# A change to a kernel

A Trainium2 kernel in raw Bass. Each change is traced through the code before it is run; then its result is given, and at the end why.

## The inputs

From the reference program:

~~~python
D_MODEL = 1024
BATCH = 1
SEQ = 512
DEPTH = 1
PLE_DIM = 256
NSA_HEADS = 8
NSA_GROUPS = 2
NSA_HPG = NSA_HEADS // NSA_GROUPS
HEAD_DIM = 64
CMP_LEN = 32
CMP_STRIDE = 16
CMP_HIDDEN = 256
SEL_LEN = 64
SEL_TOP = 16
WINDOW = 512
Q_BLOCK = 128
FORCE_SCORE = 1e4
CONV_CH = 512
CONV_WIDTH = 31
D_FF = 2816
FFN_CONV_WIDTH = 3
EPS = 1e-6
NEG = -1e30
NSA_Q = NSA_HEADS * HEAD_DIM
NSA_KV = 3 * 2 * NSA_GROUPS * HEAD_DIM
NSA_GATE = 3 * NSA_HEADS
CONV_IN = 2 * CONV_CH
MERGE = 2 * D_MODEL
N_IN = NSA_Q + NSA_KV + NSA_GATE + CONV_IN + MERGE
IN_SPLITS = (NSA_Q, NSA_Q + NSA_KV, NSA_Q + NSA_KV + NSA_GATE, NSA_Q + NSA_KV + NSA_GATE + CONV_IN)
DEPTH_2 = 2
N_MIXERS = 2
N_HEADS = 16
HEAD_DIM_2 = D_MODEL // N_HEADS
CONV_WIDTH_2 = 3
D_FF_2 = 4 * D_MODEL
N_ATTN = (DEPTH_2 + 1) // 2
N_CONV = DEPTH_2 // 2
RMS_EPS = 1e-6
NEG_INF = -1e30
_drawn_inputs = setup_inputs
def setup_inputs(seed=0):
    out = dict(first_inputs(seed))
    for name, value in second_inputs(seed + 1).items():
        if name != "x":
            out[name + "_2"] = value
    return out
def setup_inputs(seed=0):
    import zlib
    import numpy as np
    out = dict(_drawn_inputs(seed))
    spreads = {}
    factors = {'cmp_pos_k': 64.0,
     'cmp_pos_v': 8.0,
     'conv_b': 2.876,
     'conv_ln_b': 5.488,
     'b_conv_out': 3.117,
     'ffn_conv_b': 2.696,
     'g_ple': 5.619}
    for name, (base, spread) in spreads.items():
        noise = np.random.default_rng([zlib.crc32(name.encode()), seed]).standard_normal(out[name].shape)
        drawn = base * np.exp(spread * noise) if base else spread * noise
        out[name] = __import__('jax').numpy.asarray(drawn.astype(out[name].dtype))
    for name, factor in factors.items():
        out[name] = (out[name] * factor).astype(out[name].dtype)
    return out
~~~

## The kernel

This version passes the check below. Parts that the changes do not touch are left out, as marked.

~~~python
from contextlib import ExitStack
import numpy as np
import concourse.bass as bass
from concourse import mybir
P = 128
S = 512
D = 1024
DC = D // P
HD = 64
NEG = -1e30
EPS = 1e-6
RAW = 2
UW = 1024
CONV_TAPS = 31
PAD = CONV_TAPS - 1
CT = 4
NC1 = 31
NCP = 32
# ... lines 19 to 29 left out
def layout_units():
    u, at = 0, {}
    def stage(name, n):
        nonlocal u
        at[name] = u
        u += n
# ... lines 36 to 43 stand in the diff
    stage("pairs", 19)
    stage("mix", 8)
    stage("w_out", 8)
    for kind, p in ffn_order(len(FF1_PARTS)):
        stage(f"ffn_{kind}{p}", 2 * FF1_PARTS[p] if kind == "up" else 8)
    stage("ple0", 10)
    stage("forget", 1)
    stage("fox", 24)
    stage("fox_out", 8)
    for kind, p in ffn_order(len(FF2_PARTS)):
        stage(f"mlp1_{kind}{p}", 8)
    stage("ple1", 10)
    stage("conv3", 24)
# ... lines 57 to 78 left out
def build(nc, x_in, p_in, weights, vectors, out):
    U = layout_units()
    with ExitStack() as ctx:
        def sb(name, shape, dt=F32, scope=ctx):
            return scope.enter_context(nc.sbuf_tensor(name, shape, dt))
        def sem(name):
            return ctx.enter_context(nc.semaphore(name))
        w_raw = sb("w_raw", [P, RAW, UW])
        w_hi = sb("w_hi", [P, 2, UW], F32R)
        w_lo = sb("w_lo", [P, 2, UW], F32R)
        X = sb("resid", [P, DC, S])
        xg_hi = sb("xg_hi", [P, DC, S], F32R)
        xg_lo = sb("xg_lo", [P, DC, S], F32R)
# ... lines 92 to 94 left out
        T = sb("tile_a", [P, 2, S])
        T2 = sb("tile_b", [P, 2, S])
        vec = sb("vec", [P, NVEC])
        ident = sb("ident", [P, P])
# ... lines 99 to 110 left out
        token = sb("token", [P, 14])
        head_sel = sb("head_sel", [P, 16])
        m1 = ExitStack()
        conv_acc = sb("conv_acc", [P, CT, S], scope=m1)
        with ExitStack() as early:
            sb("before_glu", [P, S], scope=early)
            glu = sb("glu", [P, CT, PAD + S], scope=early)
        o_hi = sb("o_hi", [P, 4, S], F32R, m1)
        sb("end_of_glu", [P, S + CT * (PAD + S) - 4 * S], scope=m1)
        o_lo = sb("o_lo", [P, 4, S], F32R, m1)
# ... lines 121 to 133 stand in the diff
            kk_lo = sb("kk_lo", [P, 2, S], F32R, att)
            vv_hi = sb("vv_hi", [P, 2, QB, P], F32R, att)
            vv_lo = sb("vv_lo", [P, 2, QB, P], F32R, att)
            kc_f = sb("kc_f", [P, NCP], scope=att)
            kc_hi = sb("kc_hi", [P, NCP], F32R, att)
            kc_lo = sb("kc_lo", [P, NCP], F32R, att)
            vc_f = sb("vc_f", [NCP, P], scope=att)
            vc_hi = sb("vc_hi", [NCP, P], F32R, att)
            vc_lo = sb("vc_lo", [NCP, P], F32R, att)
            gates = sb("gates", [P, QB, 32], scope=att)
            q_hi = sb("q_hi", [P, 2, S], F32R, att)
            q_lo = sb("q_lo", [P, 2, S], F32R, att)
            prob_c = sb("prob_c", [P, 2, QB, NCP], scope=att)
# ... lines 147 to 165 left out
        with ExitStack() as fx:
# ... lines 167 to 177 left out
            with ExitStack() as early:
                logf = sb("logf", [P, 4, S], scope=early)
            fo_hi = sb("fo_hi", [P, DC, S], F32R, fx)
            fo_lo = sb("fo_lo", [P, DC, S], F32R, fx)
            c_rows = sb("c_rows", [P, S], scope=fx)
            c_hi = sb("c_hi", [P, S], F32R, fx)
            c_head = sb("c_head", [P, 2, S], F32R, fx)
        with ExitStack() as c3:
            cy_hi = sb("cy_hi", [P, DC, S], F32R, c3)
            cy_lo = sb("cy_lo", [P, DC, S], F32R, c3)
            c3t = sb("c3t", [P, 5, S], scope=c3)
        ps = ctx.enter_context(nc.psum_tensor("ps", [P, 8, S], F32))
        w_loaded = [sem(f"w_loaded{s}") for s in range(RAW)]
        w_hi_ready = sem("w_hi_ready")
# ... lines 192 to 198 stand in the diff
            sem(f"norm_{n}") for n in ("ssq", "rms", "inverse", "diag", "broadcast", "r"))
        prep_hi, prep_lo = sem("prep_hi"), sem("prep_lo")
        post_t, post_x = sem("post_t"), sem("post_x")
        final_x = sem("final_x")
# ... lines 203 to 209 stand in the diff
        s_ln = stage_sems("ln", "sum", "mean", "cent", "sq", "acc", "var", "sd", "inv", "diag", "bc", "r", "n", "act", "hi", "lo")
        s_mix = stage_sems("mix", "a", "y", "hi", "lo")
        att_names = ("scores", "peak", "exps", "inv", "probs", "turned", "hi", "lo", "pv", "ohi", "olo")
        A1 = stage_sems("nsa", *att_names, "qhi", "qlo", "c", "cs")
        A2 = stage_sems("fox", *att_names, "qkhi", "qklo", "vs", "vturned", "vhi", "crow")
        s_fg = stage_sems("forget", "dve", "act")
        s_ffn = stage_sems("ffn", "tap", "conv", "t2", "gelu", "h", "hhi", "hlo")
        s_mlp = stage_sems("mlp", "s", "hi", "lo")
        s_ple = stage_sems("ple", "phi", "plo", "epe", "e", "sig", "g", "x")
        s_c3 = stage_sems("c3", "zz", "z2", "tap", "y", "hi", "lo")
        def vcol(name, i, n=1):
            return vec[:, ds(i + VEC[name], n)]
        def norm2_col(layer, which, i):
            return vec[:, ds(i + (VEC["norm2"] + (layer * 6 + which) * DC), 1)]
        block = ctx.enter_context(nc.Block())
        @block.sync
        def _(sp):
# ... lines 227 to 238 stand in the diff
                    load(i * RAW + s, s)
            for u in range(U["end"] // RAW * RAW, U["end"]):
                sp.wait_ge(w_ready, u - RAW + 1)
                load(u, u % RAW)
            for m in range(DC):
                sp.wait_ge(post_x, 5 * DC + m + 1)
                sp.dma_start(out[:, m:m + 1, :], X[:, m:m + 1, :]).then_inc(out_stored, 16)
            sp.wait_ge(out_stored, 16 * DC)
        @block.gpsimd
        def _(pool):
            pool.memset(ident[:], 0.0).then_inc(c_pool, 1)
# ... lines 250 to 268 left out
            def low(u, slot):
                pool.wait_ge(w_hi_ready, u + 1)
                pool.tensor_tensor(w_lo[:, slot, :], w_raw[:, slot, :], w_hi[:, slot, :].bitcast(F32),
                                   ALU.subtract).then_inc(w_ready, 1)
# ... lines 273 to 278 left out
        def _(pe):
            def three(o, w, x, wl, xl, start, stop):
                pe.matmul(o, w, x, start=start, stop=False)
                pe.matmul(o, w, xl, start=False, stop=False)
                return pe.matmul(o, wl, x, start=False, stop=stop)
            def wblock(slot, k):
                return w_hi[:, slot, k * P:(k + 1) * P], w_lo[:, slot, k * P:(k + 1) * P]
            def unit(u, slot, xh, xl, n=DC, o=None, first=0, k_ready=None, wait_bank=True, inc=True):
                if first == 0:
                    pe.wait_ge(w_ready, u + 1)
                if wait_bank:
                    pe.wait_ge(bank_free, u + 1)
                o = ps[:, slot, :] if o is None else o
                for k in range(n):
                    if k_ready is not None:
                        pe.wait_ge(k_ready[0], k_ready[1] + k + 1)
                    wh, wl = wblock(slot, first + k)
                    mm = three(o, wh, xh[:, k, :], wl, xl[:, k, :], k == 0, k == n - 1)
                return mm.then_inc(unit_done, 1) if inc else mm
            def part(u, slot, k0, k1, xh=xg_hi, xl=xg_lo):
                if k0 == 0:
                    pe.wait_ge(w_ready, u + 1)
                    pe.wait_ge(bank_free, u + 1)
                for k in range(k0, k1):
                    wh, wl = wblock(slot, k)
                    mm = three(ps[:, slot, :], wh, xh[:, k, :], wl, xl[:, k, :], k == 0, k == DC - 1)
                if k1 == DC:
                    mm.then_inc(unit_done, 1)
# ... lines 307 to 310 left out
            def norm_sums(n):
                pe.wait_ge(summed, 10 * n)
                for tb in range(QB):
                    mm = pe.matmul(ps[:, 7, tb:tb + 1], sq_sum[:, 0, tb * P:(tb + 1) * P], mean_col[:], start=True, stop=True)
                mm.then_inc(ssq_done, 1)
# ... lines 316 to 321 left out
            def first_two(u0, n, prep):
                unit(u0, u0 % 2, xg_hi, xg_lo, k_ready=(prep_lo, DC * prep))
                norm_sums(n)
                unit(u0 + 1, (u0 + 1) % 2, xg_hi, xg_lo)
                norm_spread(n)
            def rest(u0, n):
                with pe.Fori(1, n // 2) as i:
                    for j in range(2):
                        unit(i * 2 + (u0 + j), (u0 + j) % 2, xg_hi, xg_lo)
            pe.wait_ge(c_pool, 11)
            pe.wait_ge(c_dve, 4)
            pe.wait_ge(c_act, 4)
# ... lines 334 to 368 stand in the diff
            uu = U["gates"]
            unit(uu, uu % 2, xg_hi, xg_lo)
            for j in range(2):
                pe.wait_ge(bank_free, U["values"] + j + 1 + CREDIT)
                for tb in range(QB):
                    mm = pe.transpose(ps[:, 2 + j, tb * P:(tb + 1) * P], T2[:, j, tb * P:(tb + 1) * P], ident[:])
                mm.then_inc(s_kv["turned"], 1)
            pe.wait_ge(s_gate["sig"], 1)
            for tb in range(QB):
                mm = pe.transpose(ps[:, 4, tb * 32:(tb + 1) * 32], sq[0:32, 0, tb * P:(tb + 1) * P], ident[0:32, 0:32])
            mm.then_inc(s_gate["turned"], 1)
            def attention(A, q, k, v, pt, probs, h, r0, idx, branch_bank):
# ... lines 381 to 397 left out
                def turn(kb):
# ... lines 399 to 403 left out
                    for qi in range(kb, QB):
                        off = P_OFF[qi] + kb * P
                        mm = pe.transpose(ps[:, b, qi * P:(qi + 1) * P], probs[:, off:off + P], ident[:])
                    mm.then_inc(A["turned"], 1)
# ... lines 408 to 419 left out
            pe.wait_ge(s_kv["lo"], 4)
            pe.wait_ge(s_cmp["klo"], 2)
            for p in range(4):
                qp = (q_hi[:, p % 2, :], q_lo[:, p % 2, :])
                pe.wait_ge(A1["qlo"], p + 1)
                def cmp_scores(hd):
# ... lines 426 to 429 left out
                    for qi in range(QB):
# ... lines 431 to 434 left out
                        mm = pe.matmul(o, ident_r[:], cmp_mask_r[:, qi, :], start=False, stop=True)
                    mm.then_inc(A1["scores"], 1)
                def cmp_turn(hd):
# ... lines 438 to 441 left out
                    for qi in range(QB):
                        mm = pe.transpose(ps[0:NCP, b, qi * P:(qi + 1) * P], prob_c[:, hd, qi, :], ident[:])
                    mm.then_inc(A1["turned"], 1)
# ... lines 445 to 464 left out
                def two_steps(new, old, last, n):
                    ns, (_, ot, ov) = new[0], old
                    ns(0); ns(1); fill(n, 2, 5); ot(0); ot(1); ns(2); ov(0, False, last); ot(2); ns(3); fill(n, 5, 8)
                    ov(1, False, last); ot(3); ov(2, False, last); ov(3, False, last)
# ... lines 469 to 488 left out
            for tb in range(QB):
                mm = pe.matmul(ps[:, 5, tb:tb + 1], T[:, 1, tb * P:(tb + 1) * P], mean_ch[:, 0:1], start=True, stop=True)
# ... lines 491 to 517 left out
            def ple_embed(n):
                u0 = U[f"ple{n}"]
                pe.wait_ge(s_ple["plo"], n + 1)
                for half in range(2):
                    uu = u0 + half
                    pe.wait_ge(w_ready, uu + 1)
                    for m in range(4):
# ... lines 525 to 527 left out
                        for k in range(2):
                            wh, wl = wblock(uu % 2, 2 * m + k)
                            mm = three(ps[:, 2 + t % 4, :], wh, p_hi[:, k, :], wl, p_lo[:, k, :], k == 0, k == 1)
# ... lines 531 to 541 left out
            def fox_turn(p, slot):
                pe.wait_ge(A2["vs"], p + 1)
                for tb in range(QB):
                    mm = pe.transpose(ps[:, slot, tb * P:(tb + 1) * P], fv[:, 0, tb * P:(tb + 1) * P], ident[:])
# ... lines 546 to 614 left out
        def _(dve):
            def scaled(u, slot, out, n_done=None):
                dve.wait_ge(unit_done, u + 1)
                dve.tensor_tensor(out, ps[:, slot:slot + 1, :], R[:], ALU.mult).then_inc(bank_free, 1)
# ... lines 619 to 622 left out
            def low(out, x, hi, done):
                dve.tensor_tensor(out, x, hi.bitcast(F32), ALU.subtract).then_inc(done, 1)
# ... lines 625 to 628 left out
            def add_square(n, m, j):
                dve.wait_ge(squared, m + (DC * (n - 1) + 1))
                dve.wait_ge(summed, m + (10 * (n - 1) + CREDIT))
                dve.tensor_tensor(sq_sum[:], sq_sum[:], sq[:, j:j + 1, :], ALU.add).then_inc(summed, 1)
# ... lines 633 to 650 left out
            dve.memset(token[:, 0:1], 0.0).then_inc(bank_free, CREDIT)
            for n, key in enumerate(("exps", "lo", "olo", "probs")):
                for g, A in enumerate((A1, A2)):
                    dve.memset(token[:, 4 * g + n + 1:4 * g + n + 2], 0.0).then_inc(A[key], CREDIT)
            dve.memset(token[:, 9:10], 0.0).then_inc(s_mrg["sig"], CREDIT)
            norm_start(1)
            dve.memset(glu[:, :, 0:PAD], 0.0).then_inc(s_glu["gated"], 1)
            dve.wait_ge(vec_loaded, 16)
            dve.wait_ge(c_pool, 11)
            with dve.Fori(0, DC // 2) as i:
                for j in range(2):
                    m = i * 2 + j
                    add_square(1, m, j)
                    prep_low(0, m, vcol("g_mix", m))
            norm_inverse(1)
            dve.wait_ge(r_done, 1)
            u0 = U["glu"]
            with dve.Fori(0, CT) as i:
                dve.wait_ge(s_glu["gated"], i + 1)
                for j in range(2):
                    scaled(i * 2 + (u0 + j), j, T[:, j:j + 1, :])
                dve.wait_ge(s_glu["sig"], i + 1)
                dve.tensor_tensor(glu[:, ds(i, 1), PAD:PAD + S], T[:, 0:1, :], T2[:, 0:1, :], ALU.mult).then_inc(s_glu["gated"], 1)
            for j in range(4):
                uu = U["cmp_in"] + j
                dve.wait_ge(unit_done, uu + 1)
# ... lines 677 to 683 stand in the diff
                for g in range(2):
                    src = kv_dup[:, 2 * kv + g, :].rearrange("p (c s) -> p s c", s=16)
                    for half in range(2):
                        o = blk[:, kv, 8 * half:8 * half + 8, g * NC1:(g + 1) * NC1]
                        at = VEC[pos] + 8 * half
                        dve.tensor_tensor(o, src[:, 0:16:2, half:half + NC1],
                                          vec[:, at:at + 8].unsqueeze(2).to_broadcast([P, 8, NC1]), ALU.add).then_inc(s_cmp["blk"], 1)
# ... lines 691 to 728 stand in the diff
            for j in range(2):
                dve.wait_ge(s_kv["hi"], 3 + j)
                low(vv_lo[:, j], ps[:, 2 + j, :].rearrange("p (a b) -> p a b", b=P), vv_hi[:, j], s_kv["lo"])
            dve.wait_ge(s_gate["turned"], 1)
            dve.tensor_copy(gates[:], ps[:, 4, 0:QB * 32].rearrange("p (a b) -> p a b", b=32)).then_inc(s_gate["ready"], 1)
            dve.wait_ge(s_kv["lo"], 4)
            def merge_gate(p, i):
                uu, m = pair_units(p)[i], 4 * p + i
                scaled(uu, uu % 2, merge[:, m:m + 1, :])
            def peak(A, e, par, st, qi, b):
                dve.wait_ge(A["scores"], e + 1)
                dve.tensor_reduce(st[:, 0, par, qi:qi + 1], ps[:, b, 0:(qi + 1) * P], AX.X, ALU.max, negate=True).then_inc(A["peak"], 1)
# ... lines 741 to 748 left out
            def split_turned(A, e, b, pt, kb):
                dve.wait_ge(A["hi"], e + 1)
                low(pt[1][:, b, kb * P:S], ps[:, 4 + b, kb * P:S], pt[0][:, b, kb * P:S], A["lo"])
            def low_q(A, out, x, hi, done):
                dve.scalar_tensor_tensor(out, x, HD ** -0.5, hi.bitcast(F32), ALU.mult, ALU.subtract).then_inc(done, 1)
            def nsa_q(p):
                uu = pair_units(p - 1)[4] if p else U["q0"]
                if p >= 2:
                    dve.wait_ge(A1["qlo"], p - 1)
                scaled(uu, uu % 2, T[:, p % 2:p % 2 + 1, :])
# ... lines 759 to 764 stand in the diff
                def cmp_peak(hd):
                    e = e0 + 9 * hd
                    sc = ps[:, 2 + e % 2, 0:QB * NCP].rearrange("p (a b) -> p a b", b=NCP)
                    dve.wait_ge(A1["scores"], e + 1)
                    if e:
                        dve.wait_ge(A1["c"], 2 * p + hd)
                    dve.tensor_reduce(c_stat[:, 0, :], sc, AX.X, ALU.max).then_inc(A1["cs"], 1)
# ... lines 772 to 774 left out
                def cmp_normalise(hd):
# ... lines 776 to 778 left out
                    dve.tensor_reduce(c_stat[:, 1, :], prob_c[:, hd], AX.X, ALU.add).then_inc(A1["cs"], 1)
# ... lines 780 to 788 left out
                def cmp_split(hd):
                    e = e0 + 9 * hd
                    dve.wait_ge(A1["hi"], e + 1)
# ... lines 792 to 794 left out
                def mx(f, qi):
                    e, n, _ = where(f)
                    peak(A1, e + qi, n % 2, stat, qi, 2 + (e + qi) % 2)
                def nrm(f, qi):
                    e, n, col = where(f)
                    normalise(A1, e + qi, n, n % 2, stat, prob[:, n % 2, :], qi, gates[:, qi, col:col + 1])
                def lo(f, kb):
                    e = where(f)[0] + kb
                    split_turned(A1, e, e % 2, (pt_hi, pt_lo), kb)
                def out_low(hd):
                    rows = slice(hd * HD, (hd + 1) * HD)
# ... lines 806 to 812 stand in the diff
                    if n < 4:
                        merge_gate(p, n)
                    elif p < 3:
# ... lines 816 to 828 stand in the diff
            acc4 = [conv_acc[:, ct, :] for ct in range(CT)]
            dve.wait_ge(s_mrg["conv"], CT * CONV_TAPS)
            dve.wait_ge(A1["qlo"], 4)
            dve.tensor_tensor(T[:, 0, :], acc4[0], acc4[1], ALU.add).then_inc(s_ln["sum"], 1)
            for ct in (2, 3):
                dve.wait_ge(s_ln["sum"], ct - 1)
                dve.tensor_tensor(T[:, 0, :], T[:, 0, :], acc4[ct], ALU.add).then_inc(s_ln["sum"], 1)
            dve.wait_ge(s_ln["mean"], 1)
            for ct in range(CT):
                dve.tensor_tensor(acc4[ct], acc4[ct], ps[:, 4, :], ALU.subtract).then_inc(s_ln["cent"], 1)
            merge_gate(3, 3)
            for ct in range(CT):
                dve.wait_ge(s_ln["sq"], ct + 1)
                if ct == 0:
                    dve.tensor_copy(T[:, 1, :], sq[:, 0, :]).then_inc(s_ln["acc"], 1)
                else:
                    dve.wait_ge(s_ln["acc"], ct)
                    dve.tensor_tensor(T[:, 1, :], T[:, 1, :], sq[:, ct % 2, :], ALU.add).then_inc(s_ln["acc"], 1)
# ... lines 847 to 853 left out
            for ct in range(CT):
                if ct >= 2:
                    dve.wait_ge(s_ln["act"], ct - 1)
                dve.tensor_tensor(T2[:, ct % 2, :], acc4[ct], R[:, 0, :], ALU.mult).then_inc(s_ln["n"], 1)
                if ct >= 1:
                    dve.wait_ge(s_ln["hi"], ct)
                    low(xg_lo[:, ct - 1, :], acc4[ct - 1], xg_hi[:, ct - 1, :], s_ln["lo"])
            dve.wait_ge(s_ln["hi"], CT)
            low(xg_lo[:, CT - 1, :], acc4[CT - 1], xg_hi[:, CT - 1, :], s_ln["lo"])
            def mix(m, j, u, slot):
                dve.wait_ge(unit_done, u + 1)
                dve.wait_ge(s_mrg["sig"], CREDIT + 4)
                dve.tensor_tensor(T[:, j:j + 1, :], ps[:, slot:slot + 1, :], merge[:, ds(m, 1), :], ALU.mult).then_inc(s_mix["a"], 1)
                dve.scalar_tensor_tensor(T2[:, j:j + 1, :], ps[:, slot + 2:slot + 3, :], vcol("b_conv_out", m), merge[:, ds(m + DC, 1), :],
                                         ALU.add, ALU.mult).then_inc(bank_free, 1)
                dve.wait_ge(s_mix["a"], m + 1)
                dve.wait_ge(bank_free, u + (1 + CREDIT))
                dve.tensor_tensor(T[:, j:j + 1, :], T[:, j:j + 1, :], T2[:, j:j + 1, :], ALU.add).then_inc(s_mix["y"], 1)
                dve.wait_ge(s_mix["hi"], m + 1)
# ... lines 873 to 875 left out
            def add_to(dst, m, u, slot):
                dve.wait_ge(unit_done, u + 1)
                dve.wait_ge(bank_free, u + CREDIT)
                dve.tensor_tensor(dst[:, ds(m, 1), :], dst[:, ds(m, 1), :], ps[:, slot:slot + 1, :], ALU.add).then_inc(bank_free, 1)
# ... lines 880 to 890 left out
            for kind, p in ffn_order(len(FF1_PARTS)):
                u0 = U[f"ffn_{kind}{p}"]
                base = sum(FF1_PARTS[:p])
                if kind == "up":
                    with dve.Fori(0, FF1_PARTS[p]) as m:
                        for j in range(2):
# ... lines 897 to 902 left out
                            dve.wait_ge(bank_free, uu + (1 + CREDIT))
                            dve.scalar_tensor_tensor(y[:, :, 1:S], t[:, :, 0:S - 1], vcol("ffn_w", tile + 44), y[:, :, 1:S],
                                                     ALU.mult, ALU.add).then_inc(s_ffn["tap"], 1)
                            dve.wait_ge(s_ffn["tap"], done + 1)
                            dve.scalar_tensor_tensor(y[:, :, 2:S], t[:, :, 0:S - 2], vcol("ffn_w", tile), y[:, :, 2:S],
                                                     ALU.mult, ALU.add).then_inc(s_ffn["conv"], 1)
                        dve.wait_ge(s_ffn["gelu"], m + (base + 1))
                        dve.wait_ge(s_ffn["conv"], m * 2 + (2 * base + 2))
# ... lines 911 to 922 left out
            def ple_gate(n, norm_n, dst, last):
                dve.wait_ge(s_ple["e"], DC * (n + 1))
                dve.memset(token[:, 10 + n:11 + n], 0.0).then_inc(bank_free, 2)
# ... lines 926 to 928 left out
                def body(m, j, u, slot):
                    scaled(u, slot, T[:, j:j + 1, :])
                    dve.wait_ge(s_ple["sig"], m + (DC * n + 1))
                    if dst is X:
                        dve.tensor_tensor(T[:, j:j + 1, :], E[:, ds(m, 1), :], T2[:, j:j + 1, :], ALU.mult).then_inc(s_ple["g"], 1)
                        dve.wait_ge(s_ple["g"], m + 1)
                        dve.tensor_tensor(X[:, ds(m, 1), :], X[:, ds(m, 1), :], T[:, j:j + 1, :], ALU.add).then_inc(s_ple["x"], 1)
# ... lines 936 to 994 left out
            def fox_pair(p, par, more):
                nxt, npar = p + 1, 1 - par
                e0, n0 = p * 8, p * 2
                def mx(hd, qi):
                    peak(A2, e0 + (4 * hd + qi), hd, fstat, qi, 2 + qi % 2)
                def nrm(hd, qi):
                    normalise(A2, e0 + (4 * hd + qi), n0 + hd, hd, fstat, fprob[:, hd, :], qi)
                def lo(hd, kb):
                    split_turned(A2, e0 + (4 * hd + kb), kb % 2, (fpt_hi, fpt_lo), kb)
# ... lines 1004 to 1051 left out
            def mlp(k):
                for kind, p in ffn_order(len(FF2_PARTS)):
                    u0 = U[f"mlp{k + 1}_{kind}{p}"]
                    if kind == "up":
                        def body(m, j, u, slot, base=32 * k + 8 * p, p=p):
                            t, s = T[:, j:j + 1, :], T2[:, j:j + 1, :]
                            scaled(u, slot, t)
                            dve.wait_ge(bank_free, u + (1 + CREDIT))
                            dve.scalar_tensor_tensor(s, t, 0.0, t, ALU.max, ALU.mult).then_inc(s_mlp["s"], 1)
                            dve.wait_ge(s_mlp["hi"], m + (base + 1))
# ... lines 1062 to 1064 left out
                    elif p == 0:
                        def body(m, j, u, slot):
                            dve.wait_ge(unit_done, u + 1)
                            dve.tensor_copy(M[:, ds(m, 1), :], ps[:, slot:slot + 1, :]).then_inc(bank_free, 1)
# ... lines 1069 to 1082 left out
            with dve.Fori(0, DC // 2) as i:
                for jm in range(2):
# ... lines 1085 to 1088 left out
                    dve.wait_ge(bank_free, i * 6 + (u0 + 3 * jm + 3 + CREDIT))
# ... lines 1090 to 1092 left out
                    dve.scalar_tensor_tensor(y[:, :, 1:S], z[:, :, 0:S - 1], vcol("conv3_w", m + DC), y[:, :, 1:S],
                                             ALU.mult, ALU.add).then_inc(s_c3["tap"], 1)
                    dve.wait_ge(s_c3["tap"], m * 2 + 1)
                    dve.scalar_tensor_tensor(y[:, :, 2:S], z[:, :, 0:S - 2], vcol("conv3_w", m), y[:, :, 2:S],
                                             ALU.mult, ALU.add).then_inc(s_c3["tap"], 1)
                    dve.wait_ge(s_c3["tap"], m * 2 + 2)
                    dve.tensor_tensor(c3t[:, 1:2, :], c3t[:, 0:1, :], y, ALU.mult).then_inc(s_c3["y"], 1)
                    dve.wait_ge(s_c3["hi"], m + 1)
# ... lines 1101 to 1110 left out
        def _(act):
            def copy_hi(out, x, done, scale=1.0):
                act.activation(out, x, ACT.Copy, scale=scale).then_inc(done, 1)
            def high(u, slot, loads):
                act.wait_ge(w_loaded[slot], loads)
                act.activation(w_hi[:, slot, :], w_raw[:, slot, :], ACT.Copy).then_inc(w_hi_ready, 1)
# ... lines 1117 to 1119 left out
            def splits(u0, n):
                for u in range(u0, u0 + n):
                    split(u, u % 2)
# ... lines 1123 to 1135 left out
            def taken(u):
                act.wait_ge(bank_free, u + (1 + CREDIT))
            def square(n, src, m, j):
                act.wait_ge(summed, m + (10 * (n - 1) + 1))
                act.activation(sq[:, j:j + 1, :], src[:, ds(m, 1), :], ACT.Square).then_inc(squared, 1)
            def prep_high(m, g):
                act.activation(xg_hi[:, ds(m, 1), :], X[:, ds(m, 1), :], ACT.Copy, scale=g).then_inc(prep_hi, 1)
# ... lines 1143 to 1147 left out
                act.activation(R[:, 0, :], ps[:, 7, :], ACT.Copy).then_inc(r_done, 1)
            def norm(n, u0=None):
                norm_root(n)
                if u0 is not None:
                    split(u0, u0 % 2)
                norm_copy(n)
# ... lines 1154 to 1170 stand in the diff
            act.activation(cmp_mask_r[:], cmask[:], ACT.Copy).then_inc(c_act, 1)
            act.activation(ones_r[:], ones[:], ACT.Copy).then_inc(c_act, 1)
            norm(1, U["glu"])
            def glu_gate(m, j, u, slot):
                if j == 1:
                    taken(u)
                    act.activation(T2[:, 0:1, :], T[:, 1:2, :], ACT.Sigmoid).then_inc(s_glu["sig"], 1)
            units(U["glu"], 8, glu_gate, begun=True)
            splits(U["cmp_in"], 4)
# ... lines 1180 to 1199 stand in the diff
            act.activation(sq[:, 0, :], T[:, 0, :], ACT.Sigmoid).then_inc(s_gate["sig"], 1)
            for j in range(2):
                act.wait_ge(s_kv["turned"], j + 1)
                copy_hi(vv_hi[:, j], ps[:, 2 + j, :].rearrange("p (a b) -> p a b", b=P), s_kv["hi"])
            def exps(A, e, par, st, pr, qi, b):
                act.wait_ge(A["peak"], e + 1)
                act.activation(pr[:, P_OFF[qi]:P_OFF[qi] + (qi + 1) * P], ps[:, b, 0:(qi + 1) * P], ACT.Exp,
                               bias=st[:, 0, par, qi:qi + 1], accum_out=st[:, 1, par, qi:qi + 1]).then_inc(A["exps"], 1)
            def turned_hi(A, e, b, pt, kb):
                act.wait_ge(A["turned"], e + 1)
                copy_hi(pt[:, b, kb * P:S], ps[:, 4 + b, kb * P:S], A["hi"])
# ... lines 1211 to 1216 left out
            for p in range(4):
# ... lines 1218 to 1222 left out
                def cmp_hi(hd):
                    e = e0 + 9 * hd
                    act.wait_ge(A1["turned"], e + 1)
# ... lines 1226 to 1231 left out
                def hi(f, kb):
# ... lines 1233 to 1241 left out
                def two_steps(new, old, n):
                    ex(new, 0); ex(new, 1); hi(old, 0); hi(old, 1); ex(new, 2); hi(old, 2); ex(new, 3)
                    if n < 4:
                        gate_done(n)
                    elif p < 3:
                        nsa_q(p + 1)
                    hi(old, 3)
# ... lines 1249 to 1259 left out
            def merge_sigmoid(m):
                tiles = merge[:, m:m + 4, :]
                act.activation(tiles, tiles, ACT.Sigmoid).then_inc(s_mrg["sig"], 1)
# ... lines 1263 to 1265 left out
            for ct in range(CT):
                act.wait_ge(s_ln["cent"], ct + 1)
                if ct >= 2:
                    act.wait_ge(s_ln["acc"], ct - 1)
                act.activation(sq[:, ct % 2, :], conv_acc[:, ct, :], ACT.Square).then_inc(s_ln["sq"], 1)
# ... lines 1271 to 1275 left out
            for ct in range(CT):
                act.wait_ge(s_ln["n"], ct + 1)
                act.activation(conv_acc[:, ct, :], T2[:, ct % 2, :], ACT.Silu, bias=vcol("ln_b", ct), scale=vcol("ln_g", ct)).then_inc(s_ln["act"], 1)
                act.wait_ge(s_ln["act"], ct + 1)
# ... lines 1280 to 1296 left out
            act.dma_start(p_raw[:], p_in[0]).then_inc(p_loaded, 16)
# ... lines 1298 to 1379 left out
            def fox_pair(p, par, more):
# ... lines 1381 to 1384 left out
                def hi(hd, kb):
# ... lines 1386 to 1442 left out
            def conv3_pair(i, begun=0):
                u0 = U["conv3"]
                for jm in range(2):
# ... lines 1446 to 1450 left out
                    act.activation(c3t[:, 4:5, :], c3t[:, 3:4, :], ACT.Copy, scale=vcol("conv3_w", m + 2 * DC)).then_inc(s_c3["z2"], 1)
# ... lines 1452 to 1463 left out
def _pack(w, rows=None, cols=None):
    w = w if cols is None else w[:, cols]
    k, n = w.shape
    return w.reshape(k // P, P, n // P, P).transpose(2, 1, 0, 3).reshape(n // P, P, k)
def _full(t):
    return np.concatenate([t, np.zeros((*t.shape[:-1], UW - t.shape[-1]), t.dtype)], -1) if t.shape[-1] < UW else t
def _weights(a):
    U = layout_units()
    f = np.float32
    w_in = a["w_in"][0]
    nq, kv0 = 512, 512
    gates0, conv0 = kv0 + 768, kv0 + 768 + 24
    merge0 = conv0 + 1024
    out = []
    def add(stage, t):
        assert len(out) == U[stage], stage
        out.extend(_full(t))
    def inter(*ts):
        return np.stack(ts, 1).reshape(-1, *ts[0].shape[1:])
    add("glu", inter(_pack(w_in[:, conv0:conv0 + 512]), _pack(w_in[:, conv0 + 512:conv0 + 1024])))
    dup = [w_in[:, kv0 + i * P + g * HD:kv0 + i * P + (g + 1) * HD] for i in range(2) for g in range(2)]
# ... lines 1485 to 1494 stand in the diff
    add("gates", _pack(gate))
    heads = np.concatenate([np.arange(g * 256 + p * HD, g * 256 + (p + 1) * HD) for p in range(4) for g in range(2)])
    q, merge = _pack(w_in[:, heads]), _pack(w_in[:, merge0:])
    add("q0", q[:1])
    add("pairs", np.concatenate([np.stack([merge[4 * p], merge[4 * p + 1], *q[p + 1:p + 2], merge[4 * p + 2], merge[4 * p + 3]])
                                 for p in range(4)]))
    add("mix", np.concatenate([_pack(a["w_o_nsa"][0][heads]), _pack(a["w_conv_out"][0])], -1))
    add("w_out", _pack(a["w_out"][0]))
    up, down = a["w_up"][0], a["w_down"][0]
    for kind, p in ffn_order(len(FF1_PARTS)):
        r = slice(P * sum(FF1_PARTS[:p]), P * sum(FF1_PARTS[:p + 1]))
        add(f"ffn_{kind}{p}", inter(_pack(up[:, :22 * P][:, r]), _pack(up[:, 22 * P:][:, r])) if kind == "up" else _pack(down[r]))
# ... lines 1507 to 1562 left out
~~~

## The check

Each version is built for the chip and then run in the instruction-level simulator with its race detector on. The run must end, and the outputs must be finite and agree with the reference within bounds. A version can fail by a data race, a semaphore race, a deadlock, NaN or inf, wrong values, a read of memory that it has not written, or a refusal by the build. The simulator fills memory that was never written with NaN and refuses most reads of bytes that still belong to an earlier tile.

## Change 1, to the kernel above

~~~diff
--- before.py
+++ after.py
@@ -36,8 +36,8 @@
     stage("glu", 8)
     stage("cmp_in", 4)
     stage("cmp_hidden", 8)
+    stage("keys", 2)
     stage("cmp_out", 1)
-    stage("keys", 2)
     stage("values", 2)
     stage("gates", 1)
     stage("q0", 1)
@@ -121,13 +121,13 @@
         with ExitStack() as early:
             cmask = sb("cmask", [P, QB, NCP], scope=early)
             causal = sb("causal", [P, P], scope=early)
+            hid = sb("hid", [2 * NC1, 2, 2 * P], scope=early)
+            hid_hi = sb("hid_hi", [P, 2, 2, 2 * NC1], F32R, early)
+            hid_lo = sb("hid_lo", [P, 2, 2, 2 * NC1], F32R, early)
             kv_dup = sb("kv_dup", [P, 4, S], scope=early)
             blk = sb("blk", [P, 2, 16, 2 * NC1], scope=early)
             blk_hi = sb("blk_hi", [P, 2, 16, 2 * NC1], F32R, early)
             blk_lo = sb("blk_lo", [P, 2, 16, 2 * NC1], F32R, early)
-            hid = sb("hid", [P, 2, 2, 2 * NC1], scope=early)
-            hid_hi = sb("hid_hi", [P, 2, 2, 2 * NC1], F32R, early)
-            hid_lo = sb("hid_lo", [P, 2, 2, 2 * NC1], F32R, early)
         merge = sb("merge", [P, 16, S], scope=m1)
         with ExitStack() as att:
             kk_hi = sb("kk_hi", [P, 2, S], F32R, att)
@@ -192,7 +192,8 @@
         w_ready = sem("w_ready")
         unit_done = sem("unit_done")
         bank_free = sem("bank_free")
-        x_loaded, vec_loaded, p_loaded, out_stored = (sem(n) for n in ("x_loaded", "vec_loaded", "p_loaded", "out_stored"))
+        vec_loaded, p_loaded, out_stored = (sem(n) for n in ("vec_loaded", "p_loaded", "out_stored"))
+        x_loaded = [sem(f"x_loaded{c}") for c in range(DC // 2)]
         c_pool, c_dve, c_act = sem("const_pool"), sem("const_dve"), sem("const_act")
         squared, summed = sem("squared"), sem("summed")
         ssq_done, rms_done, inv_done, diag_done, bcast_done, r_done = (
@@ -203,7 +204,7 @@
         def stage_sems(stage, *names):
             return {n: sem(f"{stage}_{n}") for n in names}
         s_glu = stage_sems("glu", "sig", "gated")
-        s_cmp = stage_sems("cmp", "dup", "blk", "hi", "lo", "gelu", "ghi", "glo", "out", "khi", "klo")
+        s_cmp = stage_sems("cmp", "dup", "blk", "hi", "lo", "gelu", "turned", "ghi", "glo", "out", "khi", "klo")
         s_kv = stage_sems("kv", "hi", "lo", "turned")
         s_gate = stage_sems("gate", "sig", "turned", "ready")
         s_mrg = stage_sems("merge", "sig", "conv")
@@ -227,12 +228,15 @@
             def load(u, slot):
                 sp.dma_start(w_raw[:, slot:slot + 1, :].rearrange("p a n -> p (a n)"),
                              weights[ds(u, 1)].rearrange("a p n -> (a p) n")).then_inc(w_loaded[slot], 16)
-            sp.dma_start(X[:, 0:1, :], x_in[:, 0:1, :]).then_inc(x_loaded, 16)
+            def load_x(c):
+                sp.dma_start(X[:, 2 * c:2 * c + 2, :], x_in[:, 2 * c:2 * c + 2, :]).then_inc(x_loaded[c], 16)
+            load_x(0)
             sp.dma_start(vec[:], vectors).then_inc(vec_loaded, 16)
+            load_x(1)
             load(0, 0)
-            sp.dma_start(X[:, 1:DC, :], x_in[:, 1:DC, :]).then_inc(x_loaded, 16)
-            for s in range(1, RAW):
-                load(s, s)
+            load_x(2)
+            load_x(3)
+            load(1, 1)
             with sp.Fori(1, U["end"] // RAW) as i:
                 for s in range(RAW):
                     sp.wait_ge(w_ready, i * RAW + (s + 1 - RAW))
@@ -334,35 +338,43 @@
             first_two(U["glu"], 1, 0)
             rest(U["glu"], 8)
             units(U["cmp_in"], 4, xg_hi, xg_lo)
+            def hidden_turn(kv):
+                pe.wait_ge(s_cmp["gelu"], kv + 1)
+                for half in range(2):
+                    mm = pe.transpose(ps[:, 6 + kv, half * 64:half * 64 + 2 * NC1], hid[:, kv, half * P:(half + 1) * P],
+                                      ident[0:2 * NC1, 0:2 * NC1])
+                mm.then_inc(s_cmp["turned"], 1)
             for kv in range(2):
                 pe.wait_ge(s_cmp["lo"], kv + 1)
                 for i in range(4):
                     uu = U["cmp_hidden"] + 4 * kv + i
                     pe.wait_ge(w_ready, uu + 1)
                     for c in range(4):
-                        for half in range(2):
-                            wh, wl = wblock(uu % 2, 2 * c + half)
-                            mm = three(ps[:, 2 + 2 * kv + half, 0:2 * NC1], wh, blk_hi[:, kv, 4 * i + c, :],
-                                       wl, blk_lo[:, kv, 4 * i + c, :], i == 0 and c == 0, i == 3 and c == 3)
+                        o = ps[0:2 * NC1, 2 + kv, 0:2 * P]
+                        xh, xl = blk_hi[:, kv, 4 * i + c, :], blk_lo[:, kv, 4 * i + c, :]
+                        wh, wl = (w[:, uu % 2, c * 2 * P:(c + 1) * 2 * P] for w in (w_hi, w_lo))
+                        mm = three(o, xh, wh, xl, wl, i == 0 and c == 0, i == 3 and c == 3)
                     mm.then_inc(unit_done, 1)
+                    if kv == 1 and i == 1:
+                        hidden_turn(0)
+            unit(U["keys"], U["keys"] % 2, xg_hi, xg_lo)
+            hidden_turn(1)
+            unit(U["keys"] + 1, (U["keys"] + 1) % 2, xg_hi, xg_lo)
             uu = U["cmp_out"]
             sl = uu % 2
             pe.wait_ge(w_ready, uu + 1)
             pe.wait_ge(s_cmp["glo"], 2)
             for half in range(2):
                 wh, wl = wblock(sl, half)
-                three(ps[:, 6, 0:2 * NC1], wh, hid_hi[:, 0, half, :], wl, hid_lo[:, 0, half, :], half == 0, half == 1)
+                three(ps[:, 4, 0:2 * NC1], wh, hid_hi[:, 0, half, :], wl, hid_lo[:, 0, half, :], half == 0, half == 1)
             for g in range(2):
                 for half in range(2):
                     cols = slice(256 + half * HD, 256 + (half + 1) * HD)
                     own = slice(g * NC1, (g + 1) * NC1)
-                    o = ps[0:NC1, 7, g * HD:(g + 1) * HD]
+                    o = ps[0:NC1, 5, g * HD:(g + 1) * HD]
                     mm = three(o, hid_hi[:, 1, half, own], w_hi[:, sl, cols], hid_lo[:, 1, half, own], w_lo[:, sl, cols],
                                half == 0, half == 1)
             mm.then_inc(unit_done, 1)
-            for j in range(2):
-                uu = U["keys"] + j
-                unit(uu, uu % 2, xg_hi, xg_lo)
             for j in range(2):
                 uu = U["values"] + j
                 unit(uu, uu % 2, xg_hi, xg_lo)
@@ -677,7 +689,7 @@
                 dve.tensor_tensor(kv_dup[0:HD, j, :], ps[0:HD, uu % 2, :], R[0:HD, 0, :], ALU.mult).then_inc(s_cmp["dup"], 1)
                 dve.tensor_tensor(kv_dup[HD:P, j, 0:S - 1], ps[HD:P, uu % 2, 1:S], R[HD:P, 0, 1:S], ALU.mult).then_inc(bank_free, 1)
             dve.memset(kc_f[:], 0.0).then_inc(s_cmp["out"], 1)
-            dve.memset(vc_f[:], 0.0).then_inc(bank_free, 9)
+            dve.memset(vc_f[:], 0.0).then_inc(bank_free, 8)
             dve.wait_ge(s_cmp["dup"], 4)
             dve.wait_ge(bank_free, U["keys"] + CREDIT)
             for kv, pos in enumerate(("pos_k", "pos_v")):
@@ -691,38 +703,48 @@
             for kv in range(2):
                 dve.wait_ge(s_cmp["hi"], kv + 1)
                 low(blk_lo[:, kv], blk[:, kv], blk_hi[:, kv], s_cmp["lo"])
-            def taps(ct, k0, k1):
-                for k in range(k0, min(k1, CONV_TAPS)):
-                    acc, src, w = conv_acc[:, ct, :], glu[:, ct, k:k + S], vcol("conv_w", ct * CONV_TAPS + k)
+            def taps(n0, n1):
+                for n in range(n0, n1):
+                    ct, k = divmod(n, CONV_TAPS)
+                    acc, src, w = conv_acc[:, ct, :], glu[:, ct, k:k + S], vcol("conv_w", n)
                     if k == 0:
                         ins = dve.tensor_scalar(acc, src, w, vcol("conv_b", ct), ALU.mult, ALU.add)
                     else:
-                        dve.wait_ge(s_mrg["conv"], ct * CONV_TAPS + k)
+                        dve.wait_ge(s_mrg["conv"], n)
                         ins = dve.scalar_tensor_tensor(acc, src, w, acc, ALU.mult, ALU.add)
                     ins.then_inc(s_mrg["conv"], 1)
+            def hidden_low(kv):
+                dve.wait_ge(s_cmp["ghi"], kv + 1)
+                low(hid_lo[:, kv], ps[:, 6 + kv, 0:P].rearrange("p (a b) -> p a b", b=64)[:, :, 0:2 * NC1], hid_hi[:, kv],
+                    s_cmp["glo"])
+            def keys(j):
+                uu = U["keys"] + j
+                scaled(uu, uu % 2, T[:, j:j + 1, :])
+                dve.wait_ge(s_kv["hi"], j + 1)
+                low(kk_lo[:, j, :], T[:, j, :], kk_hi[:, j, :], s_kv["lo"])
             dve.wait_ge(s_glu["gated"], CT + 1)
-            taps(0, 0, CONV_TAPS)
-            taps(1, 0, CONV_TAPS)
-            for kv in range(2):
-                dve.wait_ge(s_cmp["ghi"], kv + 1)
-                low(hid_lo[:, kv], hid[:, kv], hid_hi[:, kv], s_cmp["glo"])
+            taps(0, 18)
+            hidden_low(0)
+            taps(18, 28)
+            keys(0)
+            hidden_low(1)
+            taps(28, 33)
+            keys(1)
+            dve.memset(token[:, 13:14], 0.0).then_inc(bank_free, 1)
             dve.wait_ge(unit_done, U["cmp_out"] + 1)
             dve.wait_ge(s_cmp["out"], 1)
-            dve.tensor_copy(kc_f[0:HD, 0:NC1], ps[0:HD, 6, 0:NC1]).then_inc(s_cmp["out"], 1)
-            dve.tensor_copy(kc_f[HD:P, 0:NC1], ps[HD:P, 6, NC1:2 * NC1]).then_inc(s_cmp["out"], 1)
-            dve.tensor_copy(vc_f[0:NC1, :], ps[0:NC1, 7, 0:P]).then_inc(s_cmp["out"], 1)
+            dve.tensor_copy(kc_f[0:HD, 0:NC1], ps[0:HD, 4, 0:NC1]).then_inc(s_cmp["out"], 1)
+            dve.tensor_copy(kc_f[HD:P, 0:NC1], ps[HD:P, 4, NC1:2 * NC1]).then_inc(s_cmp["out"], 1)
+            dve.tensor_copy(vc_f[0:NC1, :], ps[0:NC1, 5, 0:P]).then_inc(s_cmp["out"], 1)
             dve.wait_ge(s_cmp["khi"], 2)
             dve.wait_ge(s_cmp["out"], 4)
             low(kc_lo[:], kc_f[:], kc_hi[:], s_cmp["klo"])
             low(vc_lo[:], vc_f[:], vc_hi[:], s_cmp["klo"])
-            for j in range(2):
-                uu = U["keys"] + j
-                scaled(uu, uu % 2, T[:, j:j + 1, :])
-                dve.wait_ge(s_kv["hi"], j + 1)
-                low(kk_lo[:, j, :], T[:, j, :], kk_hi[:, j, :], s_kv["lo"])
+            taps(33, 39)
             for j in range(2):
                 uu = U["values"] + j
                 scaled(uu, uu % 2, T2[:, j:j + 1, :])
+                taps(39 + 6 * j, 45 + 6 * j)
             uu = U["gates"]
             dve.wait_ge(s_kv["lo"], 2)
             scaled(uu, uu % 2, T[:, 0:1, :])
@@ -759,6 +781,7 @@
                 dve.wait_ge(A1["qhi"], p + 1)
                 low_q(A1, q_lo[:, p % 2, :], T[:, p % 2, :], q_hi[:, p % 2, :], A1["qlo"])
             dve.wait_ge(s_gate["ready"], 1)
+            taps(51, 56)
             nsa_q(0)
             for p in range(4):
                 e0 = 18 * p
@@ -806,7 +829,7 @@
                     dve.wait_ge(A1["ohi"], 2 * p + hd + 1)
                     low(o_lo[rows, p, :], ps[rows, 6 + hd, :], o_hi[rows, p, :], A1["olo"])
                 def conv(k, n=1):
-                    taps(2 + p // 2, 16 * (p % 2) + k, 16 * (p % 2) + k + n)
+                    taps(56 + 17 * p + k, 56 + 17 * p + k + n)
                 def two_steps(new, old, n, k):
                     mx(new, 0); mx(new, 1); conv(k); lo(old, 0); nrm(new, 0); mx(new, 2); lo(old, 1); nrm(new, 1)
                     lo(old, 2); conv(k + 1); mx(new, 3); nrm(new, 2); nrm(new, 3)
@@ -816,13 +839,13 @@
                         nsa_q(p + 1)
                     lo(old, 3); conv(k + 2)
                 cmp_peak(0); mx(0, 0); cmp_normalise(0); cmp_split(0); mx(0, 1); nrm(0, 0); nrm(0, 1); conv(0, 3)
-                mx(0, 2); mx(0, 3); nrm(0, 2); nrm(0, 3); merge_gate(p, 0); conv(3)
-                two_steps(1, 0, 1, 4)
+                mx(0, 2); mx(0, 3); nrm(0, 2); nrm(0, 3); merge_gate(p, 0); conv(3, 2)
+                two_steps(1, 0, 1, 5)
                 cmp_peak(1)
-                two_steps(2, 1, 4, 7)
+                two_steps(2, 1, 4, 8)
                 cmp_normalise(1); out_low(0); cmp_split(1)
-                two_steps(3, 2, 2, 10)
-                lo(3, 0); conv(13); lo(3, 1); conv(14); lo(3, 2); conv(15); lo(3, 3)
+                two_steps(3, 2, 2, 11)
+                lo(3, 0); conv(14); lo(3, 1); conv(15); lo(3, 2); conv(16); lo(3, 3)
                 if p < 3:
                     merge_gate(p, 3)
                 out_low(1)
@@ -1154,17 +1177,13 @@
                 if u0 is not None:
                     split(u0 + 1, (u0 + 1) % 2)
             act.wait_ge(vec_loaded, 16)
-            act.wait_ge(x_loaded, 32)
             act.wait_ge(c_dve, 4)
-            for j in range(2):
-                square(1, X, j, j)
-                prep_high(j, vcol("g_mix", j))
-            high(0, 0, 16)
-            with act.Fori(1, DC // 2) as i:
-                for j in range(2):
-                    square(1, X, i * 2 + j, j)
-                    prep_high(i * 2 + j, vcol("g_mix", i * 2 + j))
-            high(1, 1, 16)
+            for m in range(DC):
+                act.wait_ge(x_loaded[m // 2], 16)
+                square(1, X, m, m % 2)
+                prep_high(m, vcol("g_mix", m))
+                if m in (3, 7):
+                    high(m // 4, m // 4, 16)
             act.wait_ge(c_pool, 11)
             act.activation(ident_r[:], ident[:], ACT.Copy).then_inc(c_act, 1)
             act.activation(causal_r[:], causal[:], ACT.Copy).then_inc(c_act, 1)
@@ -1180,20 +1199,28 @@
             for kv in range(2):
                 act.wait_ge(s_cmp["blk"], 4 * (kv + 1))
                 copy_hi(blk_hi[:, kv], blk[:, kv], s_cmp["hi"])
-            for kv in range(2):
-                splits(U["cmp_hidden"] + 4 * kv, 4)
-                for half in range(2):
-                    act.activation(hid[:, kv, half, :], ps[:, 2 + 2 * kv + half, 0:2 * NC1], ACT.Gelu_apprx_tanh).then_inc(s_cmp["gelu"], 1)
-                act.wait_ge(s_cmp["gelu"], 2 * (kv + 1))
-                copy_hi(hid_hi[:, kv], hid[:, kv], s_cmp["ghi"])
+            def hidden_gelu(kv):
+                act.activation(hid[:, kv, :], ps[0:2 * NC1, 2 + kv, 0:2 * P], ACT.Gelu_apprx_tanh).then_inc(s_cmp["gelu"], 1)
+            def hidden_high(kv):
+                act.wait_ge(s_cmp["turned"], kv + 1)
+                copy_hi(hid_hi[:, kv], ps[:, 6 + kv, 0:P].rearrange("p (a b) -> p a b", b=64)[:, :, 0:2 * NC1], s_cmp["ghi"])
+            def keys(j):
+                splits(U["keys"] + j, 1)
+                taken(U["keys"] + j)
+                copy_hi(kk_hi[:, j, :], T[:, j, :], s_kv["hi"])
+            splits(U["cmp_hidden"], 4)
+            hidden_gelu(0)
+            splits(U["cmp_hidden"] + 4, 2)
+            hidden_high(0)
+            splits(U["cmp_hidden"] + 6, 2)
+            hidden_gelu(1)
+            keys(0)
+            hidden_high(1)
+            keys(1)
             splits(U["cmp_out"], 1)
             act.wait_ge(s_cmp["out"], 4)
             copy_hi(kc_hi[:], kc_f[:], s_cmp["khi"])
             copy_hi(vc_hi[:], vc_f[:], s_cmp["khi"])
-            for j in range(2):
-                splits(U["keys"] + j, 1)
-                taken(U["keys"] + j)
-                copy_hi(kk_hi[:, j, :], T[:, j, :], s_kv["hi"])
             splits(U["values"], 2)
             splits(U["gates"], 1)
             taken(U["gates"])
@@ -1485,10 +1512,10 @@
     add("cmp_in", np.concatenate([_pack(np.concatenate([d, d], 1)) for d in dup]))
     hidden = [a[n][0].reshape(4, 4, P, 256).transpose(0, 2, 1, 3).reshape(4, P, UW) for n in ("w_cmp_k1", "w_cmp_v1")]
     add("cmp_hidden", np.concatenate(hidden))
+    kv = lambda i: w_in[:, kv0 + i * P:kv0 + (i + 1) * P]
+    add("keys", np.concatenate([_pack(kv(2)), _pack(kv(4))]))
     k2, v2 = a["w_cmp_k2"][0], a["w_cmp_v2"][0]
     add("cmp_out", np.concatenate([_pack(np.concatenate([k2, k2], 1)), v2.reshape(2, P, HD).transpose(1, 0, 2).reshape(1, P, P)], -1))
-    kv = lambda i: w_in[:, kv0 + i * P:kv0 + (i + 1) * P]
-    add("keys", np.concatenate([_pack(kv(2)), _pack(kv(4))]))
     add("values", np.concatenate([_pack(kv(3)), _pack(kv(5))]))
     gate = np.zeros((D, P), f)
     gate[:, :24] = w_in[:, gates0:gates0 + 24]
~~~

### Trace

1. The hunks in order.
 - Stage order: `keys` moves ahead of `cmp_out`.
 - SBUF: `hid*` move ahead of `kv_dup`, and `hid` becomes `[62, 2, 256]`.
 - Semaphores: `x_loaded` becomes four, and `s_cmp["turned"]` is new.
 - SP: X comes in four loads.
 - PE: hidden product transposed into banks 2, 3; turns into 6, 7; `cmp_out` into 4, 5; keys earlier.
 - DVE: `bank_free` 9→8 plus a token increment; flat tap index; `hidden_low`; `keys`; tap schedule.
 - ACT: X preparation unrolled; `hidden_gelu`, `hidden_high`, `keys`.
 - Host: weight order.

2. Unit numbers. `glu` 0..7, `cmp_in` 8..11, `cmp_hidden` 12..19, `keys` 20, 21, `cmp_out` 22, `values` 23, 24, `gates` 25. The total is unchanged, so later parities stand. The host adds `keys` before `cmp_out`, and its `kv` lambda is defined before use. The order agrees with the `assert`.

3. `bank_free`, with two credits for the two slots (the definition of `CREDIT` is left out, but `unit` waits for `u + 1`).
 - After glu and cmp_in: 2+12 = 14; the `vc_f` memset makes 22. DVE's wait `U["keys"] + CREDIT` is 22.
 - Unit 20 needs 21 and unit 21 needs 22.
 - Key scales give 23 and 24; ACT's `taken(20)` and `taken(21)` need 23 and 24.
 - The token gives 25. Unit 23 needs 24 and unit 24 needs 25; slot 0 was freed by key 0.
 - Values give 26, 27. The PE value turns need 26, 27. Gates need 26, and `taken(25)` needs 28, reached by the gate scale.
 Each count closes. Token column 13 is inside `[P, 14]`.

4. Can the new order deadlock? The body of `split` is left out; the preparation of units 0 and 1 in advance fits a wait for unit u followed by `high(u+2)`.
 - PE runs 12..15, then 16, 17, then `hidden_turn(0)`. It needs gelu 1, which ACT issues after `splits(12, 4)`; weights 16, 17 were prepared there.
 - ACT then runs splits 16, 17 (weights 18, 19) and `hidden_high(0)` waits turned 1, which PE gives without weights 18, 19.
 - PE runs 18, 19. ACT's splits 18, 19 prepare 20, 21, then gelu(1).
 - PE runs unit 20, then `hidden_turn(1)` on gelu 2, then unit 21.
 - ACT `keys(0)` waits unit 20 and DVE's scale. DVE reaches it after `hidden_low(0)`, which needs only ghi 1. DVE then waits `s_kv["hi"]` 1, given by ACT.
 - ACT `hidden_high(1)` needs turned 2, independent of DVE's next step. DVE `hidden_low(1)`, then `keys(1)`, follow in the same order on both engines.
 - PE `cmp_out` waits weight 22, prepared by split 20, and glo 2, already past on DVE. DVE waits unit 22; ACT's `splits(22)` and `out` 4 then give `khi`.
 No cycle.

5. The transposed product. `three(o, xh, wh, xl, wl, ...)` expands to xh·wh + xh·wl + xl·wh. The Trainium skill's TensorE page gives `lhsT.T @ rhs`: stationary `blk [128, 62]`, moving `[128, 256]`, output `[62, 256]`. Slice `c*256:(c+1)*256` is old blocks 2c and 2c+1, so the columns are hidden units in order. An output row is 1 KiB, inside one bank, and one accumulation group has bank 2 and one bank 3. `hidden_turn(0)` falls inside the group of bank 3 but writes bank 6, so it cannot clear that group's bits.

6. The turns. `hid[:, kv, half*P:...]` is `[62, 128]`, with a 62 by 62 identity, into `[128, 62]` at columns 0 and 64. Both readers take `0:P` in rows of 64 and then `0:62`, so columns 62, 63 are never read. The second transpose may clear bits in the bank but not data; nothing accumulates there. Types are fp32 throughout. The gelu writes every `hid` byte the transposes read. DVE's `low` has a single PSUM input.

7. PSUM neighbours.
 - Bank 7 held the norm broadcast; PE writes it after `s_cmp["lo"]`, from DVE past its `r_done` wait.
 - Banks 6, 7: DVE reads behind `ghi`, hence after ACT's read.
 - Banks 4, 5 have no hidden-stage user now. The gate turn rewrites bank 4 behind `sig`, which follows the gate scale on DVE, which follows DVE's wait for `out` 4.
 - Banks 2, 3 are rewritten by value turns; PE had already waited for gelu 2.
 No bank is open to two engines.

8. SBUF overlay. Does early `keys` overwrite a live tile? From the start of `cmask`: masks end at 1024, `hid` 3072, `hid_hi` 4064, `hid_lo` 5056, `kv_dup` 13248, `blk` 21184, `blk_hi` 29120, `blk_lo` 37056. `merge` ends at 32768, so `kk_hi` is 32768..36864 and `kk_lo` starts at 36864. Both overlap `blk_lo`, a real hazard. Its last reader is PE unit 19. ACT writes `kk_hi` after `splits(20)` and `taken(20)`; DVE's `scaled` there carries `dve.wait_ge(unit_done, u + 1)` with u = 20. The TensorE page says matmuls complete in program order, so unit 20's completion covers unit 19's reads. Closed. `hid` lies under `merge`, first written in the pair loop, after DVE's `unit_done` wait for `cmp_out`. `kc_f` starts at 49152, clear of the early tiles. The early area stays smaller than `merge` and `att` together.

9. Taps. Ranges 0–18, 18–28, 28–33, 33–39, 39–45, 45–51, 51–56, then 56+17p: k = 0–2, 3–4, 5–7, 8–10, 11–13, 14–16. For p = 3 the end is 124 = 4·31. At n = 31, `divmod` gives ct 1, k 0, a fresh start with bias; where k is not 0 the wait is for n earlier increments, which covers the accumulator read back.

10. `o_hi` lies over `glu`, and the tap order changed. `glu` begins 2048 bytes into the area, with rows of 2168 bytes: ct0 2048..4216, ct1 ..6384, ct2 ..8552. `o_hi[1]` covers 2048..4096 (ct0, taps to 30, done). `o_hi[2]` covers 4096..6144 (ct0, ct1, taps to 61, done in pair 0). `o_hi[3]` covers 6144..8192 (ct1, ct2, taps to 92); pair 2 runs 90..106, so tap 92 is among its first three. ACT's pair 3 output follows later DVE `peak` results. `o_lo` starts past `glu`. Closed.

11. X loading. Each pair has its own semaphore and ACT waits `x_loaded[m // 2]` at 16 before reading, so no shared DMA count is met early. `sq` slots still obey `summed >= m + 1`. `high(0, 0, 16)` and `high(1, 1, 16)` keep order 0, 1. `prep_low`'s body is left out; whether it orders its X read through `prep_hi` is not visible. DVE does wait `squared` m+1 from ACT first, which already follows that load.

12. T reuse: the gate scale waits `s_kv["lo"]` 2 before rewriting T[:, 0], and ACT's read precedes that through `s_kv["hi"]`. Semaphores rise by four, to about 130 named, under the 256 on the core, of which some are reserved.

13. Forecast: no fault survives. The riskiest new access is the write of `kk_hi` and `kk_lo` over `blk_lo`, closed by `dve.wait_ge(unit_done, u + 1)` for unit 20. Left-out lines, such as other users of `x_loaded` or token 13, leave a small residue.

Verdict before the run: it passes the check (chance of passing: 88 in 100).

### Result

The version passed the check.

## Why change 1 passed

A near version failed with a data race:

~~~text
RaceCondition: Single-core race (core 0)
WRITE(kk_hi) without proper synchronization with prior op READ(hid) which is PE instruction #416, but this WRITE is only synchronized with PE instructions through #415.
Prior Instruction I-487 :  PE Matmult wait:S[cmp_gelu]>=2 out=[dt.float32@ps_set+3584:[[4096, 128], [1, 62]]] in=[dt.float32@ident_set:[[128, 62], [1, 62]], dt.float32@hid_set+256:[[512, 62], [1, 128]]] start_tensor_calc=True stop_tensor_calc=True is_transpose=True tile_size=(64, 128) tile_position=(0, 0) 
[cut]
~~~

From that version to this one:

~~~diff
--- before.py
+++ after.py
@@ -122,11 +122,11 @@
             cmask = sb("cmask", [P, QB, NCP], scope=early)
             causal = sb("causal", [P, P], scope=early)
+            hid = sb("hid", [2 * NC1, 2, 2 * P], scope=early)
+            hid_hi = sb("hid_hi", [P, 2, 2, 2 * NC1], F32R, early)
+            hid_lo = sb("hid_lo", [P, 2, 2, 2 * NC1], F32R, early)
             kv_dup = sb("kv_dup", [P, 4, S], scope=early)
             blk = sb("blk", [P, 2, 16, 2 * NC1], scope=early)
             blk_hi = sb("blk_hi", [P, 2, 16, 2 * NC1], F32R, early)
             blk_lo = sb("blk_lo", [P, 2, 16, 2 * NC1], F32R, early)
-            hid = sb("hid", [2 * NC1, 2, 2 * P], scope=early)
-            hid_hi = sb("hid_hi", [P, 2, 2, 2 * NC1], F32R, early)
-            hid_lo = sb("hid_lo", [P, 2, 2, 2 * NC1], F32R, early)
         merge = sb("merge", [P, 16, S], scope=m1)
         with ExitStack() as att:
~~~

The place most easily broken is the early write of `kk_hi`. With `keys` moved forward, PE issues unit 20, then `hidden_turn(1)`, then unit 21. ACT writes `kk_hi[:, 0, :]` after `taken(U["keys"] + j)`. That follows DVE's `dve.wait_ge(unit_done, u + 1)` for unit 20, which covers PE only through unit 20 and not the turn behind it.

What keeps this right is `hid = sb("hid", [2 * NC1, 2, 2 * P], scope=early)`, with `hid_hi` and `hid_lo` after it, standing before `kv_dup`. From the start of `cmask`, `hid` is then 1024..3072, under `merge` (0..32768). `merge` is first written after DVE's wait for `cmp_out`. `kk_hi` at 32768..36864 covers only part of `blk_lo` (29120..37056), last read by unit 19.

In the near version `hid` comes right after `blk_lo`, at 33024..35072, inside `kk_hi`. Its message names the write of `kk_hi` against PE instruction #416, synchronized only through #415. The wait `S[cmp_gelu]>=2`, the input `hid_set+256` and the output `ps_set+3584` (bank 7, column 0) mark #416 as the first transpose of `hidden_turn(1)`. That #415 ends unit 20 is likely; the message does not say so. The ordering rule comes from the code and the message: a wait covers only what precedes its increment.

The trace in hindsight. The forecast was right. Step 8 decided it: it laid out the overlay, closed `kk_hi` over `blk_lo` with unit 20, and separately put `hid` under `merge` behind `cmp_out`. The near run confirms that unit 20's wait would not cover a `hid` lying under `kk_hi`; step 8 did not spell out that this wait stops short of `hidden_turn(1)`. Recounted, the offsets, `bank_free` values, tap ranges and `glu` overlay agree with the code. Step 4 rested on a guess at the left-out `split` body; parts of steps 10 and 11 rested on left-out ACT code and `prep_low`. The pass settles those doubts for the simulator only; a chip run is not run.

To carry over. When a stage that writes an overlaid buffer is moved earlier, compute the byte ranges of every tile it now covers, and check that the writer's wait reaches the last reader of each, including work queued just after the awaited instruction.
